# A change to a kernel

A Trainium2 kernel in Tile. Each change is traced through the code before it is run; then its result is given, and at the end why.

## The inputs

From the reference program:

~~~python
D_MODEL = 1024
BATCH = 1
SEQ = 1024
DEPTH = 1
CONV_DIM = D_MODEL
CONV_KERNEL = 31
SSM_EXPAND = 2
SSM_DIM = SSM_EXPAND * D_MODEL
SSM_HEAD_DIM = 64
SSM_HEADS = SSM_DIM // SSM_HEAD_DIM
SSM_GROUPS = 4
SSM_STATE = 128
SSM_CONV = 4
SSM_CHUNK = 128
SSM_BC = 2 * SSM_GROUPS * SSM_STATE
FFN_DIM = 2816
FFN_CONV = 3
DN_ALPHA = (2 * DEPTH) ** 0.25
DN_BETA = (8 * DEPTH) ** -0.25
LN_EPS = 1e-5
RMS_EPS = 1e-5
IN_SIZES = (2 * CONV_DIM, SSM_DIM, SSM_DIM + SSM_BC, SSM_HEADS, D_MODEL, D_MODEL)
IN_DIM = sum(IN_SIZES)
kernel_name = "hybrid_conformer_ssd_deepnorm"
_drawn_inputs = setup_inputs
def setup_inputs(seed: int = 0) -> dict:
    key = jax.random.key(seed)
    ks = jax.random.split(key, 32)
    f32 = jnp.float32
    nrm = lambda k, shape, s: (jax.random.normal(k, shape, f32) * s).astype(f32)
    gain = lambda k, shape: 1.0 + 0.05 * jax.random.normal(k, shape, f32)
    small = lambda k, shape: 0.02 * jax.random.normal(k, shape, f32)
    dt0 = jnp.exp(jax.random.uniform(ks[12], (DEPTH, SSM_HEADS), f32)
                  * (math.log(0.1) - math.log(0.001)) + math.log(0.001))
    return {
        "x": jax.random.normal(ks[0], (BATCH, SEQ, D_MODEL), f32),
        "ln_in_g": gain(ks[1], (D_MODEL,)),
        "ln_in_b": small(ks[2], (D_MODEL,)),
        "w_in": nrm(ks[3], (DEPTH, D_MODEL, IN_DIM), D_MODEL ** -0.5),
        "conv_dw_w": nrm(ks[4], (DEPTH, CONV_KERNEL, CONV_DIM), CONV_KERNEL ** -0.5),
        "conv_dw_b": small(ks[5], (DEPTH, CONV_DIM)),
        "conv_ln_g": gain(ks[6], (DEPTH, CONV_DIM)),
        "conv_ln_b": small(ks[7], (DEPTH, CONV_DIM)),
        "w_conv_out": nrm(ks[8], (DEPTH, CONV_DIM, D_MODEL), DN_BETA * CONV_DIM ** -0.5),
        "ssm_conv_w": nrm(ks[9], (DEPTH, SSM_CONV, SSM_DIM + SSM_BC), SSM_CONV ** -0.5),
        "ssm_conv_b": small(ks[10], (DEPTH, SSM_DIM + SSM_BC)),
        "ssm_dt_bias": dt0 + jnp.log(-jnp.expm1(-dt0)),
        "ssm_a_log": jnp.log(jax.random.uniform(ks[13], (DEPTH, SSM_HEADS), f32, 1.0, 16.0)),
        "ssm_d": gain(ks[14], (DEPTH, SSM_HEADS)),
        "ssm_norm_w": gain(ks[15], (DEPTH, SSM_DIM)),
        "w_ssm_out": nrm(ks[16], (DEPTH, SSM_DIM, D_MODEL), DN_BETA * SSM_DIM ** -0.5),
        "w_o": nrm(ks[17], (DEPTH, D_MODEL, D_MODEL), DN_BETA * D_MODEL ** -0.5),
        "ln1_g": gain(ks[18], (DEPTH, D_MODEL)),
        "ln1_b": small(ks[19], (DEPTH, D_MODEL)),
        "w_ffn_up": nrm(ks[20], (DEPTH, D_MODEL, 2 * FFN_DIM), DN_BETA * D_MODEL ** -0.5),
        "ffn_dw_w": nrm(ks[21], (DEPTH, FFN_CONV, 2 * FFN_DIM), FFN_CONV ** -0.5),
        "ffn_dw_b": small(ks[22], (DEPTH, 2 * FFN_DIM)),
        "w_ffn_down": nrm(ks[23], (DEPTH, FFN_DIM, D_MODEL), DN_BETA * FFN_DIM ** -0.5),
        "ln2_g": gain(ks[24], (DEPTH, D_MODEL)),
        "ln2_b": small(ks[25], (DEPTH, D_MODEL)),
    }
def setup_inputs(seed=0):
    import zlib
    import numpy as np
    out = dict(_drawn_inputs(seed))
    spreads = {}
    factors = {'ln_in_b': 2.68,
     'conv_dw_b': 8.0,
     'conv_ln_g': 8.0,
     'conv_ln_b': 43.425,
     'ssm_conv_b': 8.0,
     'ssm_d': 8.0,
     'ssm_norm_w': 6.706,
     'ln1_b': 2.833,
     'ffn_dw_b': 8.0,
     'ln2_b': 2.812}
    for name, (base, spread) in spreads.items():
        noise = np.random.default_rng([zlib.crc32(name.encode()), seed]).standard_normal(out[name].shape)
        drawn = base * np.exp(spread * noise) if base else spread * noise
        out[name] = __import__('jax').numpy.asarray(drawn.astype(out[name].dtype))
    for name, factor in factors.items():
        out[name] = (out[name] * factor).astype(out[name].dtype)
    return out
~~~

## The kernel

This version passes the check below. Parts that the changes do not touch are left out, as marked.

~~~python
from contextlib import ExitStack
import concourse.bass as bass
import concourse.tile as tile
from concourse import mybir
from concourse.masks import make_identity, make_lower_triangular, make_upper_triangular
from concourse._compat import with_exitstack
F32 = mybir.dt.float32
F32R = mybir.dt.float32r
AF = mybir.ActivationFunctionType
ALU = mybir.AluOpType
AX = mybir.AxisListType
PSUM = bass.MemoryType.PSUM
DRAM = bass.MemoryType.DRAM
P = 128
D = 1024
T = 1024
HALF = 512
KD = D // P
FF = 2816
NF = FF // P
KC = 31
HEADS = 32
GROUPS = 4
# ... lines 24 to 29 stand in the diff
PC_LG = PC_CB + 8
PC_LB = PC_LG + 8
PC_SW = PC_LB + 8
PC_SB = PC_SW + 24 * 4
PC_FW = PC_SB + 24
PC_FB = PC_FW + 44 * 3
PC_SD = PC_FB + 44
PC_NW = PC_SD + 16
PC_N = PC_NW + 16
RW_ING, RW_INB, RW_1G, RW_1B, RW_2G, RW_2B = (i * D for i in range(6))
RW_AL = 6 * D
RW_N = RW_AL + HEADS
CT_A, CT_G, CT_X, CT_B, CT_C, CT_GA, CT_GB, CT_Z = 0, 8, 16, 32, 36, 40, 48, 56
# ... lines 43 to 47 left out
def kernel_body(
    ctx: ExitStack,
    tc: tile.TileContext,
    x: bass.AP,
    wcol: bass.AP,
# ... lines 53 to 63 left out
):
    nc = tc.nc
    V, A, G, TE, SY = nc.vector, nc.scalar, nc.gpsimd, nc.tensor, nc.sync
    def pool(name, bufs=1, **kw):
        return tc.tile_pool(name=name, bufs=bufs, reuse_waits="tile", **kw)
    const = ctx.enter_context(tc.tile_pool(name="const", bufs=1))
    big = ctx.enter_context(tc.tile_pool(name="big", bufs=4))
    wst = ctx.enter_context(tc.tile_pool(name="wst", bufs=3))
    wsp = ctx.enter_context(tc.tile_pool(name="wsp", bufs=3))
    dram = ctx.enter_context(tc.tile_pool(name="scr", bufs=1, space=DRAM))
# ... lines 74 to 76 left out
    def bank(which):
        n_ps[0] += 1
        pl, tag = (pacc, "acc") if which else (psm, "sm")
        return pl.tile([P, 512], F32, tag=tag, name=f"{tag}{n_ps[0]}")
# ... lines 81 to 98 left out
    pc = const.tile([P, PC_N + 80], F32, name="pc")
    a_log = statep.tile([P, HEADS], F32, name="a_log")
    u_halo = statep.tile([P, 24, 3], F32, name="u_halo")
    G.memset(u_halo, 0.0)
# ... lines 103 to 106 left out
    h_scr = [dram.tile([HALF, D], F32, name=f"h_scr{i}") for i in range(2)]
    hT_scr = dram.tile([P, KD, HALF], F32, name="hT_scr")
    m_scr = [dram.tile([8, P, HALF], F32, name=f"m_scr{i}") for i in range(2)]
    h1_scr = dram.tile([T, D], F32, name="h1_scr")
    first_scr = [dram.tile([2, P, HALF], F32, name=f"first_scr{j}") for j in range(NF)]
    NK = NF // 2
    b11_scr = [dram.tile([P, HALF], F32, name=f"b11_scr{k}") for k in range(NK)]
    t1_scr = [dram.tile([P, HALF], F32, name=f"t1_scr{k}") for k in range(NK)]
    b2_scr, t32_scr = (
        [dram.tile([P, T], F32, name=f"{n}_scr{k}") for k in range(NK)] for n in ("b2", "t32")
    )
    acs_scr = [dram.tile([P, P], F32, name=f"acs_scr{i}") for i in range(2)]
    nrm_scr = [dram.tile([4, P], F32, name=f"nrm_scr{i}") for i in range(2 * GROUPS)]
    c_scr = [dram.tile([8, P, HALF], F32, name=f"c_scr{i}") for i in range(2)]
    g_scr = [dram.tile([8, P, HALF], F32, name=f"g_scr{i}") for i in range(2)]
    low_scr = {
        ct: dram.tile([P, D], F32, name=f"low_scr{ct}")
# ... lines 124 to 133 stand in the diff
        with tc.high_priority(offset=4000):
            st = wst.tile([P, D], F32, tag="st", name=f"st_{name}")
            SY.dma_start(st, src)
            w = wsp.tile([P, 2, D], F32R, tag="w", name=f"w_{name}")
            casts.append(A.copy(w[:, 0, :], st))
            if kept is not None:
                SY.dma_start(w[:, 1, :].bitcast(F32), kept)
            else:
                los.append(
                    sub.tensor_tensor(
                        out=w[:, 1, :], in0=st, in1=w[:, 0, :].bitcast(F32), op=ALU.subtract
                    )
                )
            if keep is not None:
                SY.dma_start(keep, w[:, 1, :].bitcast(F32))
        return w
    def col_weights(hh, ct, sub=V):
        scr = low_scr.get(ct)
        return weights(
            wcol[ct], f"c{hh}_{ct}", None if hh else scr, scr if hh else None, sub
        )
    def issue_after(later, earlier):
        tc.add_manual_dep(
            later.ins,
            earlier.ins.name,
            mybir.DependencyInfo(mybir.DependencyClass.NoSync, mybir.DependencyReason.DATA),
            reason="issue order",
        )
    def big_tile(name):
        return Parts(big.tile([P, KD, HALF], F32R, tag="big", name=f"{name}_{i}") for i in "hl")
    def mm3(ps, wa, xa, start, stop, more=False):
        TE.matmul(ps, wa(0), xa(0), start=start, stop=False, skip_group_check=more)
        TE.matmul(ps, wa(0), xa(1), start=False, stop=False, skip_group_check=more)
        TE.matmul(ps, wa(1), xa(0), start=False, stop=stop, skip_group_check=more)
    def project(ps, w, xs):
        for k in range(KD):
            mm3(
                ps,
                lambda i: w[:, i, k * P : (k + 1) * P],
                lambda i: xs[:, i, k, :],
                k == 0,
                k == KD - 1,
            )
# ... lines 177 to 193 left out
    def row(pl, start, n, name, tag=None, eng=SY):
# ... lines 195 to 198 left out
        return V.bn_stats(out=st[:, q, :], in_=t[:, q * 512 : (q + 1) * 512])
    def ln_stats(pl, tiles, name, sts=None, keep=None):
# ... lines 201 to 206 left out
        for i, t in enumerate(tiles):
            if sts:
                st = sts[i]
            else:
                st = pl.tile([P, 2, 6], F32, tag="ln_st", bufs=2, name=f"st_{name}{i}")
                for q in range(2):
                    part = ln_part(pl, t, st, q)
# ... lines 214 to 221 left out
        V.reciprocal(out=rs, in_=rs)
# ... lines 223 to 232 left out
        with tc.high_priority(offset=6000):
# ... lines 234 to 237 left out
    in_order, parts_of, offs, aggrs, lows = [], [], [], [], []
# ... lines 239 to 246 left out
    def ln_in_first(pl, gb, fs):
        hT = big_tile("hT0")
        if True:
# ... lines 250 to 259 left out
            for pair in range(2):
                with tc.high_priority(offset=3500 if pair else 6000):
# ... lines 262 to 297 left out
                    for low in range(2):
                        for k in range(KD):
                            src = pts[k // 2][:, k % 2, :]
# ... lines 301 to 315 left out
                    for q in range(0, KD, 4):
                        lo = V.tensor_tensor(
# ... lines 318 to 323 left out
        return hT
    def second_input(pl):
        hT = big_tile("hT1")
        for k in range(0, KD, 2):
            f = pl.tile([P, 2, HALF], F32, tag="f", bufs=3, name=f"f1_{k}")
            SY.dma_start(f, hT_scr[:, k : k + 2, :])
            A.copy(hT[:, 0, k : k + 2, :], f)
            V.tensor_tensor(
                out=hT[:, 1, k : k + 2, :],
                in0=f,
                in1=hT[:, 0, k : k + 2, :].bitcast(F32),
                op=ALU.subtract,
            )
        return hT
    def residual_rows(pl, hh):
        gb = [pl.tile([P, D], F32, tag="f", bufs=3 - hh, name=f"in{hh}_{i}") for i in range(2)]
        for i in range(2):
            G.dma_start(gb[i], gin[i])
        for t in range(4):
            mv, rstd = in_norms[4 * hh + t]
            ts = slice(hh * HALF + t * P, hh * HALF + (t + 1) * P)
            xt = pl.tile([P, D], F32, tag="r", bufs=2 - hh, name=f"r{hh}_{t}")
            G.dma_start(xt, x[ts, :])
# ... lines 347 to 354 stand in the diff
                pt[:, c * HEADS : (c + 1) * HEADS],
                dtc[:, c * P : (c + 1) * P],
                quads,
                start=True,
                stop=True,
# ... lines 360 to 362 left out
        v, s, s2, q, a = (work[:, i * n : (i + 1) * n] for i in range(5))
        ea = work[:, 5 * n : 6 * n + HEADS]
# ... lines 365 to 367 left out
        A.activation(out=e, in_=v, func=AF.Abs)
        A.activation(out=ea, in_=ea, func=AF.Exp, scale=-1.0)
        V.tensor_scalar_add(s, e, 2.0)
        V.reciprocal(out=s, in_=s)
# ... lines 372 to 380 left out
        V.scalar_tensor_tensor(out=q, in0=q, scalar=1.0, in1=s, op0=ALU.add, op1=ALU.mult)
        V.tensor_scalar_max(v, v, 0.0)
        V.scalar_tensor_tensor(out=dtv, in0=q, scalar=2.0, in1=v, op0=ALU.mult, op1=ALU.add)
# ... lines 384 to 408 left out
        A.activation(out=ev, in_=pe[:, : 2 * n], func=AF.Exp)
        V.tensor_mul(wds, dtv, edc[:, 0].rearrange("p c h -> p (c h)"))
    def column(hh, hT, ct):
        ps = bank(1)
        project(ps, col_weights(hh, ct), hT)
        return ps
    def dt_columns(hh, hT, behind=None):
        with tc.high_priority(offset=4000):
            st = wst.tile([P, D], F32, tag="st", name=f"st_dt{hh}")
            dt_w = st[:, : KD * HEADS].rearrange("p (k h) -> p k h", k=KD)
            SY.dma_start(dt_w, wdt)
        ps = bank(1)
# ... lines 421 to 435 left out
    def first_columns(hh, hT, cts):
        if hh:
            return [dt_columns(hh, hT)] + [column(hh, hT, ct) for ct in cts]
        ws = [col_weights(hh, ct, sub) for ct, sub in zip(cts, (G, G, V))]
        _, root, hi, lo, lo_2, root_2, root_3 = in_order[:7]
        issue_after(casts[0], root)
        for part in parts_of[4:8]:
            issue_after(part, hi)
        for aggr in aggrs[2:4]:
            issue_after(los[2], aggr)
        issue_after(lo, los[2])
        issue_after(root_2, lows[3])
        for low in lows[4:8]:
            issue_after(low, root_3)
        issue_after(lo_2, offs[0])
        pss = [bank(1) for _ in cts]
        for q in range(2):
            ts = slice(q * 256, (q + 1) * 256)
            for n, (i, j) in enumerate(((0, 0), (1, 0), (0, 1))):
                steps = [(k, o) for k in range(KD) for o in range(3)]
                for k, o in steps if n != 1 else sorted(steps, key=lambda s: s[1]):
                    mm = TE.matmul(
                        pss[o][:, ts],
                        ws[o][:, i, k * P : (k + 1) * P],
                        hT[:, j, k, ts],
                        start=n == 0 and k == 0,
                        stop=n == 2 and k == KD - 1,
                    )
        return [dt_columns(hh, hT, mm)] + pss
    def conv4(pl, hh, ps, j, o=None, kept=None):
        u = pl.tile([P, HALF + 3], F32, tag="u", bufs=3, name=f"u{hh}_{j}")
        if o is None:
            o = pl.tile([P, HALF], F32, tag="xbc", bufs=4, name=f"xbc{hh}_{j}")
        wc = PC_SW + j * 4
        if kept is None:
            A.copy(u[:, 3:], ps)
        else:
            SY.dma_start(u[:, 3:], kept)
            ps = u[:, 3:]
        A.copy(u[:, :3], u_halo[:, j, :])
        A.activation(out=o, in_=ps, func=AF.Identity, scale=pc[:, wc + 3 : wc + 4])
        for k in range(3):
            V.scalar_tensor_tensor(
                out=o,
                in0=u[:, k : k + HALF],
                scalar=pc[:, wc + k : wc + k + 1],
                in1=o,
                op0=ALU.mult,
                op1=ALU.add,
            )
        if hh == 0:
# ... lines 487 to 506 stand in the diff
                in1=c,
# ... lines 508 to 515 stand in the diff
            silu = A.activation(
                out=zs[:, i, :], in_=column(hh, hT, CT_Z + 4 * g + i), func=AF.Silu
            )
            if g and i:
                issue_after(silu, exps[-1])
        return zs
    held = []
    def ssd_group(pl, hh, g, xT, BT, CT, zs):
# ... lines 524 to 529 left out
        ssum = pl.tile([P, HALF], F32, tag="ssum", name=f"ssum{hh}_{g}")
        for c in range(4):
            nm = f"{hh}_{g}_{c}"
            cs = slice(c * P, (c + 1) * P)
            first = hh == 0 and c == 0
# ... lines 535 to 537 left out
            SY.dma_start(
# ... lines 539 to 549 left out
            for h in range(8):
                A.activation(
# ... lines 552 to 554 left out
                    scale=-1.0,
                    bias=acs[:, c, 8 * g + h : 8 * g + h + 1],
# ... lines 557 to 564 left out
            cbm = pl.tile([P, P], F32, tag="cbm", name=f"cbm{nm}")
# ... lines 566 to 579 left out
            for i in range(4):
                pair = [(2 * i + k, py[k * HP : (k + 1) * HP, i * P : (i + 1) * P]) for k in (0, 1)]
                for h, o in pair:
                    TE.matmul(o, xs[:, h * HP : (h + 1) * HP], m[:, h, :], start=True, stop=first)
                if not first:
# ... lines 585 to 588 left out
            if not last:
                pn = bank(0)
                TE.matmul(pn, bt, xsd, start=True, stop=True)
                if first:
# ... lines 593 to 598 left out
            for i in range(4):
                k = PC_SD + 4 * g + i
                skip = V.scalar_tensor_tensor(
                    out=xT[:, i, cs],
                    in0=xT[:, i, cs],
                    scalar=pc[:, k : k + 1],
                    in1=py[:, i * P : (i + 1) * P],
# ... lines 606 to 611 stand in the diff
            sq = pl.tile([P, 4, P], F32, tag="sq", name=f"sq{nm}")
            A.activation(out=sq, in_=xT[:, :, cs], func=AF.Square)
            V.tensor_add(sq[:, 0:2], sq[:, 0:2], sq[:, 2:4])
            V.tensor_add(ssum[:, cs], sq[:, 0], sq[:, 1])
        def scaled():
            rstd = pl.tile([P, HALF], F32, tag="rstd", name=f"rstd{hh}_{g}")
            rows = pl.tile([P, P], F32, tag="rows", name=f"rows{hh}_{g}")
            pv = bank(0)
# ... lines 620 to 628 left out
            A.activation(out=rows, in_=pv[:, :P], func=AF.Sqrt, bias=eps, scale=1.0 / HALF)
            V.reciprocal(out=rows, in_=rows)
            scr = nrm_scr[hh * GROUPS + g]
            G.dma_start(scr, rows.rearrange("(j r) l -> j r l", j=4)[:, 0, :])
            G.dma_start(rstd, scr.rearrange("j l -> (j l)").partition_broadcast(P))
            for i in range(4):
# ... lines 635 to 643 left out
                held.append(by_row)
        def parts(yT):
            ks = slice((g % 2) * 4, (g % 2) * 4 + 4)
            hi, lo = yT[:, 0, ks], yT[:, 1, ks]
            for n in (slice(0, 2), slice(2, 4)):
                A.copy(hi[:, n], xT[:, n])
# ... lines 650 to 653 left out
    def ssm_out_first(pl, hh, yT):
        for j in range(8):
            w = weights(wssm[j, 0], f"so{hh}_{j}")
            ps = bank(1)
            project(ps, w, yT)
            y = pl.tile([P, HALF], F32, tag="ya", bufs=2, name=f"ya{hh}_{j}")
            A.copy(y, ps)
            SY.dma_start(y_scr[hh][j], y)
    def gate_first(pl, hh, hT, js):
        for j in js:
            pg = bank(1)
            project(pg, col_weights(hh, CT_GA + j), hT)
# ... lines 666 to 691 stand in the diff
                    return conv4(pl, hh, column(hh, hT, ct), j, o)
                if hh:
                    return conv4(pl, hh, pre[1 + n], j, o)
                return conv4(pl, hh, None, j, o, pre_scr[n])
            for g in range(GROUPS):
                BT = convolved(0, g, CT_B + g, 16 + g)
                CT = convolved(1, g, CT_C + g, 20 + g)
                xT = pl.tile([P, 4, HALF], F32, tag="x4", bufs=2, name=f"x4_{hh}_{g}")
                for i in range(4):
                    convolved(2, g, CT_X + 4 * g + i, 4 * g + i, xT[:, i, :])
                zs = z_gate(pl, hh, hT, g)
                if g:
                    gate_first(pl, hh, hT, (g - 1,))
                    scaled()
                if g == 1:
                    yT = big_tile(f"yT{hh}_0")
                if g in (1, 2):
                    parts(yT)
                split_2 = parts
                scaled, parts = ssd_group(pl, hh, g, xT, BT, CT, zs)
                if g == 3:
                    ssm_out_first(pl, hh, yT)
                    yT = big_tile(f"yT{hh}_2")
                    split_2(yT)
# ... lines 716 to 739 stand in the diff
        stats = pl.tile([P, 2, HALF], F32, tag="stats", name=f"stats{hh}")
        mean, var = stats[:, 0, :], stats[:, 1, :]
        n = 8
        pairs = [pl.tile([P, 2, HALF], F32, tag=f"c{i}", name=f"cc{hh}_{i}") for i in range(n // 2)]
        cs = []
        for i in range(n):
            G.dma_start(pairs[i // 2][:, i % 2, :], c_scr[hh][i])
            cs.append(pairs[i // 2][:, i % 2, :])
        G.tensor_add(mean, cs[0], cs[1])
        for c in cs[2:]:
            G.tensor_add(mean, mean, c)
        pm = bank(0)
        TE.matmul(pm, mean_w, mean, start=True, stop=True)
        for i, c in enumerate(cs):
# ... lines 754 to 756 left out
            else:
                sq = squares[:, i % 2, :]
                A.activation(out=sq, in_=c, func=AF.Square)
                G.tensor_add(var, var, sq)
        pv = bank(0)
        TE.matmul(pv, mean_w, var, start=True, stop=True)
        A.activation(out=var, in_=pv, func=AF.Sqrt, bias=eps)
        V.reciprocal(out=var, in_=var)
        sT = place()
        for i, c in enumerate(cs):
            V.tensor_mul(c, c, var)
            A.activation(
# ... lines 769 to 771 left out
                scale=pc[:, PC_LG + i : PC_LG + i + 1],
                bias=pc[:, PC_LB + i : PC_LB + i + 1],
# ... lines 774 to 776 left out
    def mixed(pl, hh, sT, during):
        mixT = big_tile(f"mixT{hh}")
        for j in range(8):
            ga = pl.tile([P, HALF], F32, tag="yb", bufs=2, name=f"gl{hh}_{j}")
            SY.dma_start(ga, g_scr[hh][j])
            mb = pl.tile([P, HALF], F32, tag="mb", bufs=2, name=f"ml{hh}_{j}")
# ... lines 783 to 790 left out
    def out_proj(pl, rs, hh, mixT):
# ... lines 792 to 815 left out
        for t in range(4):
            mv, rstd = ln_stats(pl, rs[t : t + 1], f"o{hh}_{t}", sts[t : t + 1])
            ln_apply(rs[t], mv, rstd, 0, g, b)
    def out_proj_pairs(pl, rs, mixT, g, b, done, behind):
        for t in range(4):
            SY.dma_start(rs[t], h_scr[1][t * P : (t + 1) * P, :])
        for pair in range(2):
# ... lines 823 to 844 left out
            for t in ts:
                mv, rstd = ln_stats(pl, rs[t : t + 1], f"o1_{t}")
                ln_apply(rs[t], mv, rstd, 0, g, b)
                done(t)
    def product(ps, w, xs, first):
        for k in range(4):
            mm3(
                ps,
                lambda i: w(i)[:, k * P : (k + 1) * P],
                lambda i: xs(i)[:, k, :],
                first and k == 0,
# ... lines 856 to 863 stand in the diff
    def ffn_blocks(tp, qp, mixT):
        g, b = row(tp, RW_1G, D, "ln1_g"), row(tp, RW_1B, D, "ln1_b")
        rows = [tp.tile([P, D], F32, tag="row", bufs=3, name=f"r{t}") for t in range(4)]
        for t in range(4):
            SY.dma_start(rows[t], h1_scr[t * P : (t + 1) * P, :])
        def by_channels(r):
            pv = []
            for q in range(2):
                pt = bank(0)
# ... lines 873 to 875 left out
                pv.append(pt.rearrange("p (k t) -> p k t", k=4))
            return pv
        def parts(dst, src):
            A.copy(dst(0), src)
            V.tensor_tensor(out=dst(1), in0=src, in1=dst(0).bitcast(F32), op=ALU.subtract)
# ... lines 881 to 892 left out
        def block_sums(t):
# ... lines 894 to 897 left out
            t0, t1, t2 = (
# ... lines 899 to 918 left out
        return {
# ... lines 920 to 923 left out
            "t2": lambda i: sums[2][:, i],
# ... lines 925 to 927 left out
    def pair_first(bl, src, name, done):
        w = weights(src, name)
        ps = bank(1)
        for q, block in enumerate(("b11", "b21")):
            product(ps, lambda i: w[:, i, q * HALF : (q + 1) * HALF], bl[block], q == 0)
            done(q, ps)
    def pair_weights(pl, src1, src2, name, shared):
        with tc.high_priority(offset=2000):
            r1, r2 = (
                wst.tile([P, D], F32, tag="st", name=f"r{n}{name}")
                if shared
                else pl.tile([P, D], F32, tag="raw", bufs=2, name=f"r{n}{name}")
                for n in "ab"
            )
# ... lines 942 to 955 stand in the diff
        ps, pz = bank(0), bank(0)
        if seeded:
            A.copy(ps, s)
        product(ps, lambda i: w24[:, i, :HALF], bl["t2"], not seeded)
        if not seeded:
            V.tensor_tensor(out=ps, in0=s, in1=ps, op=ALU.add)
        A.copy(s, ps)
        product(pz, lambda i: w3[:, i], bl["t3"], True)
        product(ps, lambda i: w10[:, i, :HALF], bl["t1"], False)
        A.copy(second_late, ps)
        V.tensor_tensor(out=second_late, in0=pz, in1=second_late, op=ALU.subtract)
        product(ps, lambda i: w24[:, i, HALF:], bl["b22"], False)
# ... lines 968 to 977 stand in the diff
        for t in range(4):
            xt = pl.tile([P, D], F32, tag="x", bufs=4, name=f"x1_{t}")
            G.dma_start(xt, x[HALF + t * P : HALF + (t + 1) * P, :])
            rows.append(xt)
        for pair in range(2):
            pts = [bank(0).rearrange("p (k t) -> p k t", k=2) for _ in range(4)]
# ... lines 984 to 999 left out
            for k in range(KD):
                A.activation(
                    out=f2[:, k, :],
                    in_=pts[k // 2][:, k % 2, :],
                    func=AF.Identity,
                    scale=gb[:, k : k + 1],
                    bias=gb[:, KD + k : KD + k + 1],
                )
            ts = slice(2 * pair * P, 2 * (pair + 1) * P)
            G.dma_start(hT_scr[:, :, ts], f2)
            b11, b21, b12, b22 = (f[:, ks] for f in (fs[pair], f2) for ks in (slice(0, 4), slice(4, 8)))
            t2 = pl.tile([P, 4, 2 * P], F32, tag="t2", name=f"t2_{pair}")
            def parts(dst, src):
                A.copy(dst(0), src)
                V.tensor_tensor(out=dst(1), in0=src, in1=dst(0).bitcast(F32), op=ALU.subtract)
            V.tensor_tensor(out=b11, in0=b11, in1=b12, op=ALU.subtract)
            V.scalar_tensor_tensor(
                out=t2, in0=b11, scalar=-1.0, in1=b22, op0=ALU.mult, op1=ALU.subtract
            )
            parts(lambda i: sums[2][:, i, :, ts], t2)
            V.tensor_tensor(out=b12, in0=b12, in1=b22, op=ALU.subtract)
            parts(lambda i: b2[:, i, 0:4, ts], b12)
            parts(lambda i: sums[1][:, i, :, ts], b11)
# ... lines 1023 to 1028 stand in the diff
            "b22": lambda i: sums[0][:, i],
            "t1": lambda i: sums[1][:, i],
            "t2": lambda i: sums[2][:, i],
            "t3": lambda i: b2[:, i, 0:4, :],
            "t4": lambda i: b2[:, i, 4:8, :],
        }
    def in_first(qp, bl, j):
        def done(q, ps):
            f = qp.tile([P, HALF], F32, tag="first", bufs=3, name=f"in_first{q}_{j}")
            if not q:
                A.copy(f, ps)
# ... lines 1040 to 1087 stand in the diff
            A.copy(f, ps)
            A.dma_start(first_scr[j][q], f)
        pair_first(bl, wup[2 * j], f"ue{j}", done)
    stores = []
    def up_rest(upp, bl, j, before):
        ws = pair_weights(upp, wup[2 * j], wup[2 * j + 1], f"{j}", j % 2 or not j)
        ug, uv = (
            upp.tile([P, T + 32], F32, tag="u", bufs=3, name=f"f{n}{j}") for n in ("ug", "uv")
        )
        s = upp.tile([P, HALF], F32, tag="s", bufs=2, name=f"s{j}")
        SY.dma_start(s, first_scr[j][0])
        SY.dma_start(ug[:, 2 : 2 + HALF], first_scr[j][1])
        G.memset(ug[:, :2], 0.0)
        G.memset(uv[:, :2], 0.0)
        early, late = slice(2, 2 + HALF), slice(2 + HALF, 2 + T)
        pair_rest(
            bl,
            ws,
            s,
            j > 1,
            uv[:, late],
            uv[:, early],
# ... lines 1110 to 1113 left out
        for jj, u in ((j, ug), (NF + j, uv)):
            o = upp.tile([P, T], F32, tag="o", bufs=3, name=f"fo{jj}")
            wc = PC_FW + 3 * jj
# ... lines 1117 to 1130 left out
        A.activation(out=og, in_=og, func=AF.Silu, bias=pc[:, PC_FB + j : PC_FB + j + 1])
# ... lines 1132 to 1139 left out
        early, late = slice(0, HALF), slice(HALF, T)
# ... lines 1141 to 1145 left out
        V.tensor_tensor(out=t[:, early], in0=a[:, late], in1=b[:, late], op=ALU.subtract)
        V.tensor_tensor(out=a[:, late], in0=a[:, early], in1=a[:, late], op=ALU.subtract)
        V.tensor_tensor(out=t[:, late], in0=t[:, early], in1=a[:, early], op=ALU.subtract)
        G.dma_start(t32_scr[j - NK], t)
        G.dma_start(t1_scr[j - NK], a[:, late])
    def down(upp, dp):
# ... lines 1152 to 1166 left out
        c4.append(upp.tile([P, HALF], F32, tag="s3", name="c4_last"))
# ... lines 1168 to 1191 left out
        def load(p, k):
# ... lines 1193 to 1203 left out
            with tc.high_priority(offset=4000):
                st = raw("dr")
# ... lines 1206 to 1291 left out
        for p, (banks, first, then) in enumerate(products):
# ... lines 1293 to 1303 left out
            ws = {k: kept.get(k) or load(p, k) for k in range(end, NK)}
# ... lines 1305 to 1308 left out
    def ln_out(dp, t, r, g, b, st=None):
        halves = [slice(q * HALF, (q + 1) * HALF) for q in range(2)]
        with tc.high_priority(offset=200 if t == 7 else 0):
            if st is not None:
                mv, rstd = ln_stats(dp, [r], f"f{t}", [st])
                mean, op, rstd = mv[:, 0, 0:1], ALU.subtract, rstd[:, 0:1]
            else:
                sums = dp.tile([P, 3], F32, tag="ln_sums", bufs=2, name=f"sums_f{t}")
                mean, op, square, rstd = sums[:, 0:1], ALU.add, sums[:, 1:2], sums[:, 2:3]
                out_of = dp.tile([P, T + 32], F32, tag="u", bufs=3, name=f"sq_f{t}")
                A.activation(
                    out=out_of[:, :D], in_=r, func=AF.Identity, scale=-1.0 / D, accum_out=mean
                )
                A.activation(out=out_of[:, :D], in_=r, func=AF.Square, bias=mean, accum_out=square)
                A.activation(out=rstd, in_=square, func=AF.Sqrt, bias=eps, scale=1.0 / D)
                V.reciprocal(out=rstd, in_=rstd)
            for cs in halves:
# ... lines 1326 to 1328 left out
                V.scalar_tensor_tensor(
                    out=r[:, cs], in0=r[:, cs], scalar=rstd, in1=b[:, cs], op0=ALU.mult, op1=ALU.add
                )
                SY.dma_start(out[t * P : (t + 1) * P, cs], r[:, cs])
    warm(46)
    with pool("lnin0", side="right") as pl:
        gb = pl.tile([P, 2 * KD], F32, name="gb_col")
        fs = []
# ... lines 1337 to 1361 stand in the diff
        def during_first(j):
            if j == 0:
# ... lines 1364 to 1371 stand in the diff
            if j == 0:
                normed.append(
                    conv_norm(
                        pl,
                        0,
                        lambda: pl.tile([P, 2, KD, HALF], F32R, tag="sT", name="sT0"),
                    )
                )
            elif j == 3:
                residual_rows(pl, 1)
# ... lines 1382 to 1388 stand in the diff
        out_proj(pl, rs, 0, mixT)
        for t in range(4):
# ... lines 1391 to 1396 stand in the diff
    with pool("trans") as tp:
        bl = ffn_blocks(tp, qp, mixT)
    n_first = 0
    def firsts_to(n):
        nonlocal n_first
        while n_first < min(n, NF):
            up_first(qp, bl, n_first)
# ... lines 1404 to 1406 left out
    upp = ctx.enter_context(pool("up"))
    before = None
    for j in range(NF):
        firsts_to(LEAD + (j + 1) * (NF - LEAD) // (NF - 1))
        before = up_rest(upp, bl, j, before)
    ffn_stack.close()
    dp = ctx.enter_context(pool("down", side="right"))
    down(upp, dp)
_OUT = "out_0_dram"
def _pack(inputs):
# ... lines 1417 to 1425 left out
    part = [w_in[:, o[i] : o[i + 1]] for i in range(9)]
    ca, cg, cz, cx, cb, cc, cdt, cga, cgb = part
    wcol = np.concatenate([flat(cols(w)) for w in (ca, cg, cx, cb, cc, cga, cgb, cz)])
# ... lines 1429 to 1482 left out
def kernel(**inputs):
# ... lines 1484 to 1487 left out
    args = [
        nc.dram_tensor(k, v.shape, mybir.dt.from_np(v.dtype), kind="ExternalInput").ap()
        for k, v in arrays.items()
    ]
    args.append(nc.dram_tensor(_OUT, (T, D), F32, kind="ExternalOutput").ap())
# ... lines 1493 to 1496 left out
~~~

## The check

Each version is built for the chip and then run in the instruction-level simulator with its race detector on. The run must end, and the outputs must be finite and agree with the reference within bounds. A version can fail by a data race, a semaphore race, a deadlock, NaN or inf, wrong values, a read of memory that it has not written, or a refusal by the build. The simulator fills memory that was never written with NaN and refuses most reads of bytes that still belong to an earlier tile. Tile gives a tile its slot at its first write; tiles of one tag take their slots in the order in which the code first writes them, while other ready work may be reordered; a deadlock over slots is found when the kernel is built. The race detector takes semaphore waits and drains, with what follows from them, as order. Queue order serves between TensorE's matmuls and transposes, except in the row-tile case below; on another engine it does not order a compute instruction's write after an earlier compute instruction's read, whatever the distance. It also counts as data races, when nothing orders them, two engines on one PSUM bank and 32-partition quadrant, reads included; two matmuls from different row tiles of one tiling mode into one bank and quadrant; and two Pool instructions in which different Q7 cores both read or both write the same 16 partitions, the cores being counted from each operand's start partition. A wait on an engine's compute instruction covers its earlier compute instructions. Most reads of SBUF or PSUM bytes last written under another tensor's name are refused, padding included.

## Change 1, to the kernel above

~~~diff
--- before.py
+++ after.py
@@ -24,6 +24,7 @@
 HP = 64
 ALPHA = 2.0 ** 0.25
 EPS = 1e-5
+PACE = 100
 PC_DTB = 0
 PC_CW = 1
 PC_CB = PC_CW + 8 * KC
@@ -124,10 +125,9 @@
         for ct in range(CT_X, CT_N)
         if not CT_GB <= ct < CT_Z
     }
-    pre_scr = [dram.tile([P, HALF], F32, name=f"pre_scr{i}") for i in range(3)]
+    pre_scr = [dram.tile([P, HALF], F32, name=f"pre_scr{i}") for i in range(4)]
     v_scr = [dram.tile([P, T + KC - 1], F32, name=f"v_scr{i}") for i in range(8)]
-    gb_scr = [dram.tile([8, P, HALF], F32, name=f"gb_scr{i}") for i in range(2)]
-    in_first_scr = [dram.tile([2, P, HALF], F32, name=f"in_first_scr{j}") for j in range(12)]
+    in_first_scr = [dram.tile([2, P, HALF], F32, name=f"in_first_scr{j}") for j in range(8)]
     y_scr = [dram.tile([8, P, HALF], F32, name=f"y_scr{i}") for i in range(2)]
     casts, los, exps = [], [], []
     def weights(src, name, keep=None, kept=None, sub=V):
@@ -347,8 +347,9 @@
             for step in ln_apply(xt, mv, rstd, 0, *gb):
                 issue_after(step, los[-1])
             G.dma_start(h_scr[hh][t * P : (t + 1) * P, :], xt)
-    def time_steps(hh, ps, dtc, work, by_head):
+    def step_bias(dtc, ps):
         A.activation(out=dtc, in_=ps, func=AF.Identity, bias=pc[:, PC_DTB : PC_DTB + 1])
+    def time_steps(hh, dtc, work, by_head):
         pt = bank(0)
         for c in range(4):
             TE.matmul(
@@ -487,20 +488,28 @@
             A.copy(u_halo[:, j, :], u[:, HALF : HALF + 3])
         A.activation(out=o, in_=o, func=AF.Silu, bias=pc[:, PC_SB + j : PC_SB + j + 1])
         return o
-    def conv31(j):
-        v = convp.tile([P, T + KC - 1], F32, tag="v", bufs=2, name=f"v{j}")
-        SY.dma_start(v, v_scr[j])
-        wc = PC_CW + j * KC
-        c = convp.tile([P, T], F32, tag="c", bufs=2, name=f"c{j}")
-        A.activation(
-            out=c,
-            in_=v[:, KC - 1 :],
-            func=AF.Identity,
-            scale=pc[:, wc + KC - 1 : wc + KC],
-            bias=pc[:, PC_CB + j : PC_CB + j + 1],
-        )
-        for k in range(KC - 1):
-            V.scalar_tensor_tensor(
+    jobs = []
+    def conv_jobs(j):
+        held_tiles = []
+        def start():
+            v = convp.tile([P, T + KC - 1], F32, tag="v", bufs=2, name=f"v{j}")
+            SY.dma_start(v, v_scr[j])
+            wc = PC_CW + j * KC
+            c = convp.tile([P, T], F32, tag="c", name=f"c{j}")
+            A.activation(
+                out=c,
+                in_=v[:, KC - 1 :],
+                func=AF.Identity,
+                scale=pc[:, wc + KC - 1 : wc + KC],
+                bias=pc[:, PC_CB + j : PC_CB + j + 1],
+            )
+            held_tiles.extend((v, c))
+        def tap(k):
+            if not held_tiles:
+                start()
+            v, c = held_tiles
+            wc = PC_CW + j * KC
+            step = V.scalar_tensor_tensor(
                 out=c,
                 in0=v[:, k : k + T],
                 scalar=pc[:, wc + k : wc + k + 1],
@@ -508,8 +517,16 @@
                 op0=ALU.mult,
                 op1=ALU.add,
             )
-        for hh in range(2):
-            SY.dma_start(c_scr[hh][j], c[:, hh * HALF : (hh + 1) * HALF])
+            if k == KC - 2:
+                for hh in range(2):
+                    SY.dma_start(c_scr[hh][j], c[:, hh * HALF : (hh + 1) * HALF])
+            return step
+        jobs.extend((tap, k) for k in range(KC - 1))
+    def fill(n, behind):
+        with tc.high_priority(offset=-PACE):
+            for tap, k in jobs[:n]:
+                issue_after(tap(k), behind)
+        del jobs[:n]
     def z_gate(pl, hh, hT, g):
         zs = pl.tile([P, 4, HALF], F32, tag="zs", bufs=2, name=f"zs{hh}_{g}")
         for i in range(4):
@@ -606,6 +623,7 @@
                     op0=ALU.mult,
                     op1=ALU.add,
                 )
+            fill(7 if hh else 4, skip)
             while held and c == 0:
                 issue_after(held.pop(), skip)
             V.tensor_mul(xT[:, :, cs], xT[:, :, cs], zs[:, :, cs])
@@ -666,26 +684,26 @@
             ga = pl.tile([P, HALF], F32, tag="ya", bufs=2, name=f"gt{hh}_{j}")
             A.activation(out=ga, in_=pg, func=AF.Sigmoid)
             SY.dma_start(g_scr[hh][j], ga)
-    def keep_first(pl, qp, pre):
+    def keep_first(qp, pre):
         fs = [qp.tile([P, HALF], F32, tag="first", bufs=3, name=f"pre{i}") for i in range(4)]
-        for i, ps in enumerate(pre[1:]):
-            A.copy(fs[i], ps)
+        for i, ps in enumerate((*pre[1:], pre[0])):
+            if i < 3:
+                A.copy(fs[i], ps)
+            else:
+                step_bias(fs[i], ps)
             A.dma_start(pre_scr[i], fs[i])
-        work = pl.tile([P, 4, 2 * P], F32, tag="t2", name="sp0")
-        by_head = pl.tile([P, P], F32, name="sp_rows0")
-        time_steps(0, pre[0], fs[3], work.rearrange("p k t -> p (k t)"), by_head)
     def mixers(hh, hT):
         pre = first_columns(hh, hT, (CT_B, CT_C, CT_X)) if hh else None
         with pool(f"mixers{hh}") as pl:
+            dtc, work, by_head = (
+                pl.tile([P, n], F32, tag=tag, name=f"{tag}_sp{hh}")
+                for n, tag in ((HALF, "rstd"), (8 * P, "m"), (P, "cbm"))
+            )
             if hh:
-                time_steps(
-                    hh,
-                    pre[0],
-                    *(
-                        pl.tile([P, n], F32, tag=tag, bufs=bufs, name=f"{tag}_sp{hh}")
-                        for n, tag, bufs in ((HALF, "rstd", 1), (8 * P, "m", 1), (P, "cbm", 1))
-                    ),
-                )
+                step_bias(dtc, pre[0])
+            else:
+                SY.dma_start(dtc, pre_scr[3])
+            time_steps(hh, dtc, work, by_head)
             scaled = parts = None
             def convolved(n, g, ct, j, o=None):
                 if g or ct > CT_X and n == 2:
@@ -716,24 +734,39 @@
                     gate_first(pl, hh, hT, (3, 4))
                     scaled()
                     parts(yT)
-                with tc.high_priority(offset=-1500):
-                    conv31(4 * hh + g)
             gate_first(pl, hh, hT, range(5, 8))
         return yT
-    def gated(pl, hh, yT, during):
+    def gated(pl, hh, hT, yT, during):
+        gbs, sigmoids = [], []
+        def gate():
+            j = len(gbs)
+            pg = bank(1)
+            project(pg, weights(wcol[CT_GB + j], f"gb{hh}_{j}"), hT)
+            gb = pl.tile([P, HALF], F32, tag="gate", bufs=5 if hh else 8, name=f"gb{hh}_{j}")
+            sigmoids.append((len(casts), A.activation(out=gb, in_=pg, func=AF.Sigmoid)))
+            gbs.append(gb)
+        def in_front():
+            for n, sigmoid in sigmoids:
+                if len(casts) > n + 4:
+                    issue_after(casts[n + 4], sigmoid)
+            sigmoids[:] = [(n, i) for n, i in sigmoids if len(casts) <= n + 4]
+        gate()
         while held:
             issue_after(held.pop(), los[-1])
+        for _ in range(7):
+            gate()
+            in_front()
         for j in range(8):
-            gb = pl.tile([P, HALF], F32, tag="gate", bufs=2, name=f"gb{hh}_{j}")
-            SY.dma_start(gb, gb_scr[hh][j])
             ya = pl.tile([P, HALF], F32, tag="yb", bufs=2, name=f"yb{hh}_{j}")
             SY.dma_start(ya, y_scr[hh][j])
             ps = bank(1)
             project(ps, weights(wssm[j, 1], f"sp{hh}_{j}"), yT)
+            in_front()
             mb = pl.tile([P, HALF], F32, tag="mb", bufs=2, name=f"mb{hh}_{j}")
             V.tensor_add(mb, ya, ps)
-            V.tensor_mul(mb, mb, gb)
+            V.tensor_mul(mb, mb, gbs[j])
             SY.dma_start(m_scr[hh][j], mb)
+            fill(4, los[-1])
             during(j)
     def conv_norm(pl, hh, place):
         squares = pl.tile([P, 2, HALF], F32, tag="sq", name=f"csq{hh}")
@@ -856,8 +889,8 @@
                 k == 3,
                 not first,
             )
-    def split_pair(pl, src, name, n=D, bufs=None, tag="w"):
-        w = pl.tile([P, 2, n], F32R, tag=tag, bufs=bufs, name=f"w_{name}")
+    def split_pair(pl, src, name, n=D, bufs=None, tag="w", padded=False):
+        w = pl.tile([P, 2, D if padded else n], F32R, tag=tag, bufs=bufs, name=f"w_{name}")[:, :, :n]
         A.copy(w[:, 0, :], src)
         V.tensor_tensor(out=w[:, 1, :], in0=src, in1=w[:, 0, :].bitcast(F32), op=ALU.subtract)
         return w
@@ -942,14 +975,20 @@
             SY.dma_start(r1, src1)
             SY.dma_start(r2, src2)
             a11, a12, a21, a22 = r1[:, :HALF], r1[:, HALF:], r2[:, :HALF], r2[:, HALF:]
-            s3 = pl.tile([P, HALF], F32, tag="s3", name=f"s3_{name}")
+            if name == "i0":
+                s3 = wst.tile([P, D], F32, tag="st", name="s3_i0")[:, :HALF]
+            else:
+                s3 = pl.tile([P, HALF], F32, tag="s3", name=f"s3_{name}")
             V.tensor_tensor(out=s3, in0=a11, in1=a21, op=ALU.add)
             V.tensor_tensor(out=a21, in0=a21, in1=a22, op=ALU.add)
             V.tensor_tensor(out=a11, in0=a21, in1=a11, op=ALU.add)
             V.tensor_tensor(out=a12, in0=a12, in1=a11, op=ALU.add)
             w24 = split_pair(wsp, r1, f"s24_{name}")
             w10 = split_pair(wsp, r2, f"s10_{name}")
-            w3 = split_pair(pl, s3, f"s3_{name}", HALF, 2)
+            if name == "i0":
+                w3 = split_pair(wsp, s3, "s3_i0", HALF, padded=True)
+            else:
+                w3 = split_pair(pl, s3, f"s3_{name}", HALF, 2)
         return w24, w10, w3
     def pair_rest(bl, ws, s, seeded, second_late, second_early, first_late):
         w24, w10, w3 = ws
@@ -968,10 +1007,9 @@
         first_late(ps)
         product(pz, lambda i: w10[:, i, HALF:], bl["t4"], False)
         V.tensor_tensor(out=second_early, in0=pz, in1=s, op=ALU.subtract)
-    IN_ROWS = [(CT_G + i, CT_A + i) for i in range(8)] + [
-        (CT_GB + 2 * i, CT_GB + 2 * i + 1) for i in range(4)
-    ]
+    IN_ROWS = [(CT_G + i, CT_A + i) for i in range(8)]
     def in_blocks(pl, qp, hT, fs, gb):
+        last_low, n_parts = in_order[-1], len(parts_of)
         sums = [qp.tile([P, 2, 4, HALF], F32R, name=f"h0s{i}") for i in (1, 2, 3)]
         b2 = big_tile("h0b2")
         rows = []
@@ -1023,6 +1061,8 @@
             V.tensor_tensor(out=b21, in0=b21, in1=t2, op=ALU.add)
             parts(lambda i: b2[:, i, 4:8, ts], b21)
             parts(lambda i: sums[0][:, i, :, ts], b22)
+        for part in parts_of[n_parts:]:
+            issue_after(part, last_low)
         return {
             "b11": lambda i: hT[:, i, 0:4, :],
             "b21": lambda i: hT[:, i, 4:8, :],
@@ -1040,48 +1080,34 @@
                 A.dma_start(in_first_scr[j][0], f)
             else:
                 A.activation(out=f, in_=ps, func=AF.Sigmoid)
-                A.dma_start(in_first_scr[j][1] if j < 8 else gb_scr[0][2 * j - 16], f)
+                A.dma_start(in_first_scr[j][1], f)
         pair_first(bl, wcol[IN_ROWS[j][0]], f"ie{j}", done)
     def in_rest(pl, bl, j):
         ws = pair_weights(pl, *(wcol[ct] for ct in IN_ROWS[j]), f"i{j}", j % 2 or not j)
         s = pl.tile([P, HALF], F32, tag="s", bufs=2, name=f"is{j}")
         SY.dma_start(s, in_first_scr[j][0])
         def half(n):
-            return pl.tile([P, HALF], F32, tag="o", bufs=4, name=f"io{n}_{j}")
-        if j < 8:
-            early_gate, late_gate = half("e"), half("l")
-            SY.dma_start(early_gate, in_first_scr[j][1])
-            v = pl.tile([P, T + KC - 1], F32, tag="v", name=f"vt{j}")
-            early, late = (v[:, KC - 1 + q * HALF : KC - 1 + (q + 1) * HALF] for q in range(2))
-            G.memset(v[:, : KC - 1], 0.0)
-            pair_rest(
-                bl,
-                ws,
-                s,
-                j > 1,
-                late,
-                early,
-                lambda ps: A.activation(out=late_gate, in_=ps, func=AF.Sigmoid),
-            )
-            V.tensor_mul(early, early, early_gate)
-            V.tensor_mul(late, late, late_gate)
-            G.dma_start(v_scr[j], v)
-        else:
-            n = 2 * j - 16
-            late, early, first = half("c"), half("b"), half("a")
-            pair_rest(
-                bl,
-                ws,
-                s,
-                True,
-                late,
-                early,
-                lambda ps: A.activation(out=first, in_=ps, func=AF.Sigmoid),
-            )
-            for hh, t in enumerate((early, late)):
-                A.activation(out=t, in_=t, func=AF.Sigmoid)
-                G.dma_start(gb_scr[hh][n + 1], t)
-            G.dma_start(gb_scr[1][n], first)
+            return pl.tile([P, HALF], F32, tag="o", bufs=3, name=f"io{n}_{j}")
+        early_gate, late_gate = half("e"), half("l")
+        SY.dma_start(early_gate, in_first_scr[j][1])
+        v = pl.tile([P, T + KC - 1], F32, tag="v", name=f"vt{j}")
+        early, late = (v[:, KC - 1 + q * HALF : KC - 1 + (q + 1) * HALF] for q in range(2))
+        G.memset(v[:, : KC - 1], 0.0)
+        pair_rest(
+            bl,
+            ws,
+            s,
+            j > 1,
+            late,
+            early,
+            lambda ps: A.activation(out=late_gate, in_=ps, func=AF.Sigmoid),
+        )
+        V.tensor_mul(early, early, early_gate)
+        done = V.tensor_mul(late, late, late_gate)
+        G.dma_start(v_scr[j], v)
+        conv_jobs(j)
+        if j > 2:
+            fill(9, done)
     def up_first(qp, bl, j):
         def done(q, ps):
             f = qp.tile([P, HALF], F32, tag="first", bufs=4, name=f"first{q}_{j}")
@@ -1337,25 +1363,25 @@
         hT = ln_in_first(pl, gb, fs)
         in_stack = ExitStack()
         qp = in_stack.enter_context(pool("inq"))
-        keep_first(pl, qp, first_columns(0, hT, (CT_B, CT_C, CT_X)))
+        keep_first(qp, first_columns(0, hT, (CT_B, CT_C, CT_X)))
         bl = in_blocks(pl, qp, hT, fs, gb)
+    mix_stack, conv_stack = ExitStack(), ExitStack()
+    convp = conv_stack.enter_context(pool("conv", side="right"))
     n_first = 0
     def in_firsts_to(n):
         nonlocal n_first
         while n_first < min(n, len(IN_ROWS)):
             in_first(qp, bl, n_first)
             n_first += 1
-    IN_LEAD = 10
+    IN_LEAD = 8
     in_firsts_to(IN_LEAD)
     with pool("in") as pl:
         for j in range(len(IN_ROWS)):
-            in_firsts_to(IN_LEAD + (j + 1) * (len(IN_ROWS) - IN_LEAD) // (len(IN_ROWS) - 1))
+            in_firsts_to(len(IN_ROWS))
             in_rest(pl, bl, j)
     in_stack.close()
-    mix_stack = ExitStack()
     states_p = mix_stack.enter_context(pool("carried", side="right"))
     states.extend(states_p.tile([P, HALF], F32, name=f"state{g}") for g in range(GROUPS))
-    convp = mix_stack.enter_context(pool("conv", side="right"))
     yT = mixers(0, hT)
     normed = []
     with pool("comb0") as pl:
@@ -1364,8 +1390,9 @@
                 normed.append(second_input(pl))
             elif j == 3:
                 residual_rows(pl, 0)
-        gated(pl, 0, yT, during_first)
-    yT = mixers(1, normed.pop())
+        gated(pl, 0, hT, yT, during_first)
+    hT = normed.pop()
+    yT = mixers(1, hT)
     mix_stack.close()
     with pool("comb1") as pl:
         def during_second(j):
@@ -1382,7 +1409,8 @@
         def norm_of_second(j):
             if j == 0:
                 normed.append(conv_norm(pl, 1, lambda: big_tile("sT1")))
-        gated(pl, 1, yT, during_second)
+        gated(pl, 1, hT, yT, during_second)
+        assert not jobs
         mixT = mixed(pl, 0, normed.pop(), norm_of_second)
     with pool("rows0") as pl:
         rs = [pl.tile([P, D], F32, name=f"r0_{t}") for t in range(4)]
@@ -1391,6 +1419,7 @@
             SY.dma_start(h1_scr[t * P : (t + 1) * P, :], rs[t])
         with pool("mix1") as mp:
             mixT = mixed(mp, 1, normed.pop(), lambda j: None)
+    conv_stack.close()
     state_stack.close()
     ffn_stack = ExitStack()
     qp = ffn_stack.enter_context(pool("ffq", side="right"))
~~~

### Trace

1. The hunks in order.
- `PACE = 100`: a priority offset.
- Scratch: `pre_scr` 3 to 4, `in_first_scr` 12 to 8, `gb_scr` gone.
- `time_steps` loses its first activation to `step_bias`.
- `conv31` becomes `conv_jobs` and `fill`; tag `c` goes from two slots to one.
- `ssd_group` gains `fill(7 if hh else 4, skip)`.
- `keep_first` stores the biased dt columns in `pre_scr[3]`; `mixers` loads them into tag `rstd`, with `work` and `by_head` in tags `m` and `cbm`.
- `gated` computes eight gates itself from `hT`; tag `gate` has 8 or 5 slots.
- `split_pair` gains `padded`; for `i0`, `s3` and `w3` move to `wst` and `wsp`.
- `IN_ROWS` shrinks to 8; `in_blocks` adds order edges; `in_rest` queues conv jobs.
- The body opens `convp` before `in` and closes it after `rows0`.

2. `pre_scr[3]`. `keep_first` runs `enumerate((*pre[1:], pre[0]))`: i=0..2 copy, i=3 calls `step_bias(fs[3], pre[0])`, then `A.dma_start(pre_scr[i], fs[i])`. Tag `first` has 3 slots, so fs[3] takes the slot freed by an earlier store; first writes run 0, 1, 2, 3 in code order. In `mixers(0)`, `SY.dma_start(dtc, pre_scr[3])` reads all [P, HALF], every element written. PSUM to SBUF on ScalarE is legal. For hh=1 `step_bias(dtc, pre[0])` does what the old first line did.

3. The work tiles. `work` is [P, 1024]; with n = 128 the largest slice ends at 6*128+32 = 800. The old hh=0 tile was 4*256 = 1024 wide as well. Tags `rstd`, `m`, `cbm` default to one slot, the same as the old explicit `bufs=1` for hh=1. Nothing printed between `keep_first` and `mixers(0)` reads the step results, so moving them later leaves no reader ahead of its writer.

4. Are all 240 taps emitted before `conv_norm` reads `c_scr`? Eight convolutions of 30 taps make 240. `in_rest` fills 9 at j = 3..7: 45. `mixers(0)`: 4 groups by 4 chunks by 4 = 64, total 109. `gated(0)`: 8*4 = 32, total 141. `mixers(1)`: 16*7 = 112, total 253. The queue empties in `mixers(1)`. `conv_norm(0)` runs inside `gated(1)`, after that, so every store to `c_scr` precedes its read and `assert not jobs` holds.

5. Tap trips. At j=3 the queue holds convolutions 0..3; tap 0 calls `start()`, which loads v_scr[0], stored by `G.dma_start(v_scr[j], v)` at j=0. Taps k = 0..8 update `c`. A middle `fill` resumes with the `held_tiles` of the same closure. k = 29 equals `KC - 2` and stores both halves. Then c1 takes the single slot after those stores; for that slot its `A.activation` waits on c0, and c0's remaining taps come earlier in the code. Each `behind` is a VectorE instruction emitted earlier: `done`, `skip`, or `los[-1]` from `weights(wssm[j, 1])` with `sub=V`. No cycle comes from these edges.

6. Is `hT` still live in `gated`? Tag `big` has 4 slots, two per `big_tile`. In `mixers`, hT0 and yT0_0 fill four; yT0_2 takes yT0_0's two after `ssm_out_first`, as before, since the later `gate_first(5..8)` already read hT. All eight gates are emitted before the j loop, so `second_input` at `during(0)` takes hT0's slots after the gate matmuls. For hh=1 hT1 is released likewise before mixT0 and sT1.

7. Five gate slots for eight gates in hh=1: can it lock? Sigmoids 0..4 fill the slots. Sigmoid 5 needs gbs[0] released by `V.tensor_mul(mb, mb, gbs[0])`, which needs `project` with wssm[0, 1]. Count casts from gate 0 as cast 0: after gate j `len(casts)` is j+1, so `casts[n + 4]` is cast j+5. Cast 8 (wssm 0) follows sigmoid 3; cast 9 follows sigmoid 4; cast 10 (wssm 2) follows sigmoid 5. Sigmoid 5 needs only cast 8, sigmoid 6 cast 9, sigmoid 7 cast 10, which needs sigmoid 5. The chain goes forward only.

8. Banks in that state: pg5, pg6, pg7 hold three `acc` banks while ps0 needs one more. The pool size is in left-out lines. `first_columns` returns four `bank(1)` tiles together, and `in_blocks` holds four `bank(0)` tiles per pair, which suggests four and four of the eight banks the Trainium skill gives per partition. With four, ps0 gets the last bank, mul 0 runs, and sigmoid 5 follows. Three would lock; the printed lines do not show three. The weight slots drain too: w5, w6 and w7 are read by matmuls into banks already held.

9. `held`: after the first `gate()`, `issue_after(held.pop(), los[-1])` puts group 3's row step behind gate 0's low part. That low part needs a staging slot, and a `w` slot that the `gate_first` matmuls release, none of which reads yT's second half. Sigmoid 0 may wait for mixer memory freed by the row step, but the row step waits on the low part, not on the sigmoid. Closed.

10. The `i0` tiles. r1, r2 and `s3` take the three `st` slots; w24, w10 and the padded w3 take the three `w` slots. All eight `in_first` calls precede (`IN_LEAD = 8`), and i1's weights come after in code. Padded w3 is [P, 2, 1024] cut to 512, and `product` reads k*P up to 512, all written. The pad is never read.

11. Space in the `in` phase, in bytes: big 65536, wst 12288, wsp 24576, h0s 49152, first 6144; `in`: raw 8192, s3 2048, w 8192, s 4096, o 6144, v 4224; conv 2*4224+4096 = 12544. The sum is 203136 of about 208 KiB, leaving about 9,700. `pc` is 681*4 = 2724, `u_halo` 288, `a_log` 128; the remaining constants sit in left-out lines and are mostly 512-byte squares. `comb1`: sT 32768, c 16384, stats and sq 8192, gate 10240, yb and mb 8192, f and r 12288, with the 102400 base and conv: 203008. Both leave room for about 6.6 KB of unseen constants; the total cannot be completed.

12. Stacks: on the right, conv opens, then `carried` opens and closes before conv closes, ahead of `state_stack.close()`. Nested order holds as far as printed. In `in_blocks`, `issue_after(part, last_low)` points at work emitted earlier in `ln_in_first`, so it cannot close a loop through printed lines. Tag `o` at 3 covers two gates per trip.

13. Weighing: no certain fault found. The riskiest new access is the gate ring in hh=1, closed by `if len(casts) > n + 4` and the bank count of step 8; space comes next. The forecast is that the version will pass, with a slot deadlock or a space refusal as the residue.

Verdict before the run: it passes the check (chance of passing: 80 in 100).

### Result

The version passed the check.

## Why change 1 passed

A near version produced NaN or inf:

~~~text
NonfiniteError: c_scr0_189 has 65536 nan elements, 100%
~~~

From that version to this one (the hunks that bear on the fault; 9 others are left out):

~~~diff
--- before.py
+++ after.py
@@ -623,5 +624,5 @@
                     op1=ALU.add,
                 )
-            fill(6 if hh else 4, skip)
+            fill(7 if hh else 4, skip)
             while held and c == 0:
                 issue_after(held.pop(), skip)
@@ -766,5 +767,5 @@
             V.tensor_mul(mb, mb, gbs[j])
             SY.dma_start(m_scr[hh][j], mb)
-            fill(3, los[-1])
+            fill(4, los[-1])
             during(j)
     def conv_norm(pl, hh, place):
@@ -1098,5 +1108,5 @@
         conv_jobs(j)
         if j > 2:
-            fill(7, done)
+            fill(9, done)
     def up_first(qp, bl, j):
         def done(q, ps):
~~~

The fragile point is a count. `in_rest` queues 30 taps for each of 8 convolutions, 240 jobs, and only the job with `k == KC - 2` stores to `c_scr`. `conv_norm(pl, 0, ...)` runs inside `gated(1)` at j = 0, after that trip's `fill`.

This version drains 5 × 9 = 45 in `in_rest`, 16 × 4 = 64 in `mixers(0)`, 8 × 4 = 32 in `gated(0)` and up to 16 × 7 = 112 in `mixers(1)`: capacity 253. The queue empties in the last but one chunk of `mixers(1)` (141 + 14 × 7 = 239, so the fifteenth chunk takes the last job), before the read is written.

The near version had 7, 4, 3 and 6: 35 + 64 + 24 + 96 = 219, and 3 more at j = 0 of `gated(1)` make 222. Seven convolutions take 210, so convolution 7 had 12 taps and no store. `G.dma_start(pairs[i // 2][:, i % 2, :], c_scr[hh][i])` at i = 7 is the likely reader: 65536 is 128 × 512, one slice of `c_scr0`, wholly NaN.

The remaining 18 jobs finished by j = 6, so an `assert not jobs` after `gated` would not catch this. The rule comes from the code's emission order, with Tile tracking dependencies as instructions are written; the check's text supplies the NaN filling.

On a chip. No chip run of this version is shown, and a pass in the simulator leaves that open.

The trace in hindsight. Step 4 decided it: its 45, 109, 141 and 253 recount exactly, and it places `conv_norm(0)` inside `gated(1)`. Step 13 put the gate ring first as the riskiest access; the near run shows the tap count was the tighter spot, with 13 jobs to spare at the end of `mixers(1)` and 17 at the read. `assert not jobs`, which step 4 cites, does not itself guard the read; the total before `conv_norm` does. Step 8 rested on a guess at the bank pool, step 11 on unseen constants, and step 9 on the left-out lines that make `by_row`. The pass settles that no slot deadlock or space refusal arises; it does not confirm the guessed bank split.

To carry over. When work is queued and drained a fixed number of items at a time, add up the drains emitted before the first reader of the results and compare with the items queued; an assertion placed after that reader does not protect it.
